# A change to a kernel

A Trainium2 kernel in Tile for eight cores. Each change is traced through the code before it is run; then its result is given, and at the end why.

## The inputs

From the reference program:

~~~python
D_MODEL = 1024
BATCH = 1
SEQ = 512
DEPTH = 1
NSA_HEADS = 16
NSA_KV_GROUPS = 4
NSA_Q_PER_GROUP = NSA_HEADS // NSA_KV_GROUPS
NSA_HEAD_DIM = 64
CMP_BLOCK = 32
CMP_STRIDE = 16
CMP_HIDDEN = 4 * NSA_HEAD_DIM
SEL_BLOCK = 64
SEL_TOPK = 8
WINDOW = 512
Q_BLOCK = 64
SSM_D_INNER = 2 * D_MODEL
SSM_HEAD_DIM = 64
SSM_HEADS = SSM_D_INNER // SSM_HEAD_DIM
SSM_GROUPS = 4
SSM_STATE = 128
SSM_CONV = 4
SSM_CHUNK = 128
FFN_HIDDEN = 2816
FFN_CONV = 3
Q_W = NSA_HEADS * NSA_HEAD_DIM
KV_W = NSA_KV_GROUPS * NSA_HEAD_DIM
NSA_GATE_W = 3 * NSA_HEADS
SSM_BC_W = SSM_GROUPS * SSM_STATE
SSM_XBC_W = SSM_D_INNER + 2 * SSM_BC_W
IN_SIZES = (Q_W, KV_W, KV_W, KV_W, KV_W, KV_W, KV_W, NSA_GATE_W, SSM_D_INNER, SSM_XBC_W, SSM_HEADS, D_MODEL, D_MODEL)
IN_W = Q_W + 6 * KV_W + NSA_GATE_W + SSM_D_INNER + SSM_XBC_W + SSM_HEADS + 2 * D_MODEL
EPS = 1e-6
NEG_INF = -1e30
kernel_name = 'hybrid_nsa_ssd_convglu_block'
~~~

## The kernel

This version passes the check below.

~~~python
import numpy as np
import ml_dtypes
import concourse.bass as bass
from concourse import mybir
from concourse.kernels.custom_comms.mesh import tile_mesh_allgather_device, tile_mesh_alltoall_device
BF = mybir.dt.bfloat16
F32 = mybir.dt.float32
AF = mybir.ActivationFunctionType
ALU = mybir.AluOpType
AX = mybir.AxisListType
NEG = -1e30
EPS = 1e-6
def input_shard_spec():
    return {}
def _consts():
    bf = ml_dtypes.bfloat16
    i = np.arange(128)
    ident = np.eye(128)
    m1 = np.where(i[None, :] > i[:, None], NEG, 0.0)
    tgt = (i[:, None] > i[None, :]).astype(float)
    tle = (i[:, None] <= i[None, :]).astype(float)
    ones = np.ones((128, 128))
    bd = (i[:, None] // 64 == i[None, :] // 64).astype(float)
    c = np.arange(32)
    t = np.arange(512)
    cend = 16 * c + 31
    vis = (t[:, None] >= cend[None, :]) & (c[None, :] < 31)
    cm1 = np.where(vis, 0.0, NEG).reshape(4, 128, 32).transpose(1, 0, 2).reshape(128, 128)
    big = np.concatenate([ident, m1, tgt, tle, ones, bd, cm1], axis=1).astype(bf)
    cm2 = np.where(vis, 0.0, NEG).T.astype(bf)
    kaug = np.zeros((32, 512 + 512 + 32))
    for r in range(3):
        kaug[r, 0:512] = t - 256
        kaug[r, 512:1024] = t - 256
        kaug[r, 1024:1056] = cend - 256
    kaug[3, 0:512] = 1.0
    kaug[4, 512:1024] = 1.0
    kaug[5, 1024:1056] = 1.0
    slq = np.zeros((8, 32, 2, 512), dtype=np.float32)
    sla = np.zeros((8, 2, 32), dtype=np.float32)
    for p in range(8):
        for h in range(2):
            s = np.float32(2.0 ** (-8.0 * (2 * p + h + 1) / 16))
            rem = float(s)
            for r in range(3):
                v = float(np.float32(rem).astype(bf))
                rem -= v
                slq[p, r, h, :] = v
                sla[p, h, r] = v
    return big, cm2, kaug.astype(bf), slq.astype(bf), sla.reshape(8, 64).astype(bf)
def kernel(tc, ins, outs):
    from contextlib import ExitStack
    nc = tc.nc
    G8 = [list(range(8))]
    sy = nc.sync
    V, A, PE, PL = nc.vector, nc.scalar, nc.tensor, nc.gpsimd
    SET_LN = "natural_log_exp_and_others"
    bigc, cm2c, kaugc, slqc, slac = _consts()
    bigd = nc.inline_tensor(bigc, name="c_big")
    cm2d = nc.inline_tensor(cm2c, name="c_cm2")
    kaugd = nc.inline_tensor(kaugc, name="c_kaug")
    slqd = nc.inline_tensor(slqc, name="c_slq")
    slad = nc.inline_tensor(slac, name="c_sla")
    w_in = ins["w_in"][0]
    gates, opener = {}, {}
    def link(d, o):
        tc.add_manual_dep(d.ins, o.ins.name, mybir.DependencyInfo(mybir.DependencyClass.Sync, mybir.DependencyReason.DATA))
    def gated(key, out, in_):
        d = sy.dma_start(out=out, in_=in_)
        if key in opener:
            link(d, opener[key])
        gates.setdefault(key, []).append(d)
    def open_gate(key, inst):
        opener[key] = inst
        for d in gates.get(key, ()):
            link(d, inst)
    g_kc, g_b, g_a = "kc", "b", "a"
    def a2a(dst, src, stream=None):
        tile_mesh_alltoall_device(tc, dst, src, "R p S f -> S p R f", replica_groups=G8, stream=stream)
    def ag(dst, src, stream=None):
        tile_mesh_allgather_device(tc, dst, src, "R p f -> S p R f", replica_groups=G8, stream=stream)
    with ExitStack() as st:
        kp = tc.keep_in_program_order
        def pre_table(name):
            kp(A.preload_act_table_set(name))
        sb = st.enter_context(tc.tile_pool(name="sb", bufs=1, side="left"))
        e1, e2 = ExitStack(), ExitStack()
        pe1 = e1.enter_context(tc.tile_pool(name="e1", bufs=1, side="left", reuse_waits="tile"))
        pe2 = e2.enter_context(tc.tile_pool(name="e2", bufs=1, side="right", reuse_waits="tile"))
        wk = e2.enter_context(tc.tile_pool(name="wk", bufs=2, side="right", reuse_waits="tile"))
        psA = st.enter_context(tc.tile_pool(name="psA", bufs=6, space=bass.MemoryType.PSUM))
        psB = st.enter_context(tc.tile_pool(name="psB", bufs=2, space=bass.MemoryType.PSUM))
        def T(shape, dt, name):
            return sb.tile(shape, dt, name=name)
        def T1(shape, dt, name):
            return pe1.tile(shape, dt, name=name)
        def T2(shape, dt, name):
            return pe2.tile(shape, dt, name=name)
        def bank(pool=psA, tag="bk"):
            return pool.tile([128, 512], F32, name="bk", tag=tag)
        xt = T1([128, 4, 1024], BF, "xt")
        xs_ap = ins["x"][0].rearrange("(t p) d -> p t d", p=128)
        cb = T([128, 7 * 128], BF, "cb")
        A.dma_start(out=cb[:, 0:128], in_=bigd[:, 0:128])
        for t in range(4):
            (sy if t % 2 else A).dma_start(out=xt[:, t, :], in_=xs_ap[:, t, :])
        ident, m1, tgt, tle, ones, bd, cm1 = [cb[:, 128 * i:128 * i + 128] for i in range(7)]
        PM = T([8, 128], BF, "PM")
        PQ = T([2, 128], BF, "PQ")
        PP = T([16, 128], BF, "PP")
        R = {"n1w": 0, "kg": 8, "qg": 9, "pe": 10}
        PC = T([5, 512], BF, "PC")
        sy.dma_start(out=PM[0:8, :], in_=ins["norm1_w"][0].rearrange("(k p) -> k p", p=128))
        psp = sy.partition_id()
        par = psp & 1
        grp2 = psp & 6
        def wload(name, segs, eng=sy):
            n = sum(s[1] for s in segs)
            w = T1([128, 8, n], BF, name)
            o = 0
            for off, c in segs:
                eng.dma_start(out=w[:, :, o:o + c],
                              in_=w_in[:, bass.ds(off, c)].rearrange("(k p) c -> p k c", p=128))
                o += c
            return w
        A.dma_start(out=cb[:, 128:896], in_=bigd[:, 128:896])
        wkk = wload("wkk", [(grp2 * 32 + 1536, 64), (grp2 * 32 + 2048, 64)])
        wq = wload("wq", [(psp * 128, 128)])
        sy.dma_start(out=PQ[0:1, :], in_=ins["nsa_k_gain"][0:1, 1:3, :].rearrange("a b d -> a (b d)"))
        for h in range(2):
            sy.dma_start(out=PQ[1:2, 64 * h:64 * h + 64], in_=ins["nsa_q_gain"][0:1, :])
        KT = [T2([96, 512], BF, "KTs"), T2([96, 512], BF, "KTw"), T2([96, 128], BF, "KTc")]
        PL.memset(KT[2][:, 32:128], 0.0)
        QT1 = T2([96, 2, 512], BF, "QT1")
        QT2 = T2([96, 2, 512], BF, "QT2")
        sy.dma_start(out=QT1[64:96, :, :], in_=slqd[bass.ds(psp, 1), :, :, :].rearrange("a r h q -> r (a h) q"))
        slab = T([128, 2, 32], BF, "slab")
        sy.dma_start(out=slab[:].rearrange("p a b -> p (a b)"), in_=slad[bass.ds(psp, 1), :].broadcast_to([128, 64]))
        wv = wload("wv", [(grp2 * 32 + 1792, 64), (grp2 * 32 + 2304, 64), (psp * 6 + 2560, 6), (psp * 4 + 7728, 4)])
        dtb = T([128, 12], BF, "dtb")
        for i, nm in enumerate(("ssm_dt_bias", "ssm_a_log", "ssm_d")):
            sy.dma_start(out=dtb[:, 4 * i:4 * i + 4], in_=ins[nm][0:1, bass.ds(psp * 4, 4)].broadcast_to([128, 4]))
        wxs = wload("wxs", [(psp * 256 + 4656, 256)])
        cwv, cbv = ins["ssm_conv_w"][0], ins["ssm_conv_b"]
        for src, r, n in ((cwv, 0, 4), (cbv, 4, 1)):
            sy.dma_start(out=PC[r:r + n, 0:256], in_=src[:, bass.ds(psp * 256, 256)])
            sy.dma_start(out=PC[r:r + n, 256:512].rearrange("r (a c) -> r a c", a=2),
                         in_=src[:, 2048:3072].rearrange("r (a c) -> r a c", a=2)[:, :, bass.ds(grp2 * 64, 128)])
        wkc = wload("wkc", [(par * 256 + grp2 * 32 + 1024, 64)])
        w1 = T1([128, 16, 256], BF, "w1")
        w2 = T1([128, 2, 64], BF, "w2")
        for cnd, a, b in ((par == 0, "cmp_wk1", "cmp_wk2"), (par == 1, "cmp_wv1", "cmp_wv2")):
            sy.dma_start(out=w1[:], in_=ins[a][0].rearrange("(j p) c -> p j c", p=128), cond=cnd)
            sy.dma_start(out=w2[:], in_=ins[b][0].rearrange("(j p) c -> p j c", p=128), cond=cnd)
        sy.dma_start(out=PP[:], in_=ins["cmp_pe_k"][0].rearrange("(j u) d -> j (u d)", u=2), cond=par == 0)
        sy.dma_start(out=PP[:], in_=ins["cmp_pe_v"][0].rearrange("(j u) d -> j (u d)", u=2), cond=par == 1)
        wB = wload("wB", [(grp2 * 64 + 6704, 128)])
        wC = wload("wC", [(grp2 * 64 + 7216, 128)])
        wz = wload("wz", [(psp * 256 + 2608, 256)])
        cm2 = T([96, 512], BF, "cm2")
        PL.memset(cm2[32:64, :], 0.0)
        PL.memset(cm2[64:96, :], 0.0)
        kcg = T([32, 64], BF, "kcg")
        wg = wload("wg", [(psp * 256 + 7760, 256)])
        xo = T([128, 1024], BF, "xo")
        PL.memset(xo[64:128, :], 0.0)
        sy.dma_start(out=xo[0:64, :], in_=ins["x"][0, bass.ds(psp * 64, 64), :])
        PM2 = T([128, 128], BF, "PM2")
        PL.memset(PM2[:], 0.0)
        R2 = {"n2w": 0, "snw": 8, "fw": 12, "fb": 30}
        sy.dma_start(out=PM2[0:8, :], in_=ins["norm2_w"][0].rearrange("(k p) -> k p", p=128))
        sy.dma_start(out=PM2[8:10, :], in_=ins["ssm_norm_w"][0, bass.ds(psp * 256, 256)].rearrange("(i p) -> i p", p=128))
        FW = (128, 128, 96)
        for gv in range(2):
            for i in range(3):
                sy.dma_start(out=PM2[12 + 9 * gv + 3 * i:15 + 9 * gv + 3 * i, 0:FW[i]],
                             in_=ins["ffn_conv_w"][0, :, bass.ds(psp * 352 + 2816 * gv + 128 * i, FW[i])])
            sy.dma_start(out=PM2[30 + 3 * gv:32 + 3 * gv, :],
                         in_=ins["ffn_conv_b"][0, bass.ds(psp * 352 + 2816 * gv, 256)].rearrange("(i p) -> i p", p=128))
            sy.dma_start(out=PM2[32 + 3 * gv:33 + 3 * gv, 0:96],
                         in_=ins["ffn_conv_b"][0:1, bass.ds(psp * 352 + 2816 * gv + 256, 96)])
        ppl = PL.partition_id()
        pdv = V.partition_id()
        pre_table(SET_LN)
        ss = T([128, 4], F32, "ss")
        mh = T([128, 4], F32, "mh")
        PL.memset(mh[:], -0.5)
        epsb = T([128, 1], F32, "epsb")
        PL.memset(epsb[:], EPS)
        onf = T([128, 128], F32, "onf")
        PL.memset(onf[:], 1.0)
        idf = T([128, 128], F32, "idf")
        V.tensor_copy(idf[:], ident)
        PMT = T([128, 128], F32, "PMT")
        PCT = T([128, 4, 8], F32, "PCT")
        hT = T1([128, 8, 512], BF, "hT")
        def tp(dst, src, n, cols=128):
            b = bank()
            bb = b[:, 0:64].bitcast(BF)[0:cols, 0:n]
            PE.transpose(bb, src, ident[0:n, 0:n])
            V.tensor_copy(dst, bb)
        def pc(name, i=0, n=1):
            return PMT[:, R[name] + i:R[name] + i + n]
        tp(PMT[:, 0:8], PM[:], 8)
        xb = [bank() for _ in range(4)]
        xv = [b[:].bitcast(BF).rearrange("p (k q) -> p k q", k=2) for b in xb]
        for t in range(4):
            for k in range(8):
                PE.transpose(xv[k // 2][:, k % 2, 128 * t:128 * t + 128], xt[:, t, 128 * k:128 * k + 128], ident)
            jk = wk.tile([128, 512], F32, name="jk", tag="jk")
            if t % 2 == 0:
                A.activation(jk[:].bitcast(BF), xt[:, t, :], AF.Square, accum_out=ss[:, t:t + 1])
            else:
                V.scalar_tensor_tensor(jk[:].bitcast(BF), xt[:, t, :], 1.0, xt[:, t, :], ALU.mult, ALU.mult, accum_out=ss[:, t:t + 1])
        rs = T([128, 4], F32, "rs")
        V.tensor_scalar(rs[:], ss[:], 1.0 / 1024, EPS, ALU.mult, ALU.add)
        PL.tensor_tensor(rs[:], rs[:], mh[:], ALU.pow)
        dg1 = wk.tile([128, 512], F32, name="jk", tag="jk")
        b = bank()
        for t in range(4):
            V.tensor_scalar(dg1[:, 128 * t:128 * t + 128], idf[:], rs[:, t:t + 1], None, ALU.mult)
            PE.matmul(b[:, 128 * t:128 * t + 128], onf[:], dg1[:, 128 * t:128 * t + 128], start=True, stop=True)
        rb = T1([128, 512], F32, "rb")
        A.copy(rb[:], b[:])
        for k in range(8):
            if k % 3 == 2:
                xw = wk.tile([128, 512], F32, name="jk", tag="jk")
                A.activation(xw[:], xv[k // 2][:, k % 2, :], AF.Copy, scale=pc("n1w", k))
                PL.tensor_tensor(hT[:, k, :], xw[:], rb[:], ALU.mult)
            else:
                V.scalar_tensor_tensor(hT[:, k, :], xv[k // 2][:, k % 2, :], pc("n1w", k), rb[:], ALU.mult, ALU.mult)
        def warm(n, rhs):
            b = bank()
            for i in range(n):
                kp(PE.matmul(b[:], ident, rhs, start=i == 0, stop=i == n - 1))
        def proj(w, c0, n=128):
            b = bank()
            for k in range(8):
                PE.matmul(b[0:n, :], w[:, k, c0:c0 + n], hT[:, k, :], start=k == 0, stop=k == 7)
            return b
        for i, (o, n) in enumerate(((0, 512), (512, 512), (1024, 32))):
            kp(A.dma_start(out=KT[i][64:96, 0:n], in_=kaugd[:, o:o + n]))
        kp(A.dma_start(out=cm2[0:32, :], in_=cm2d[:, :]))
        kp(A.dma_start(out=kcg[:], in_=ins["nsa_k_gain"][0:1, 0, :].broadcast_to([32, 64])))
        tp(PMT[:, 8:10], PQ[:], 2)
        qgs = T([128, 1], F32, "qgs")
        V.tensor_scalar(qgs[:], pc("qg"), 0.125, None, ALU.mult)
        qk = [proj(wkk, 0), proj(wq, 0)]
        for b, gain, dsts in ((qk[0], pc("kg"), (KT[0][0:64, :], KT[1][0:64, :])),
                              (qk[1], qgs[:], (QT1[0:64, 0, :], QT1[0:64, 1, :]))):
            sq = wk.tile([128, 512], BF, name="sq", tag="sq")
            A.activation(sq[:], b[:], AF.Square)
            b2 = bank(psB, "ov")
            PE.matmul(b2[:], bd, sq[:], start=True, stop=True)
            ms = wk.tile([128, 512], F32, name="ms", tag="ms")
            kp(A.activation(ms[:], b2[:], AF.Ln, scale=1.0 / 64, bias=epsb[:]))
            A.activation(ms[:], ms[:], AF.Exp, scale=-0.5)
            for h in range(2):
                s = slice(64 * h, 64 * h + 64)
                V.scalar_tensor_tensor(dsts[h], b[s, :], gain[s, :], ms[s, :], ALU.mult, ALU.mult)
        for h in range(2):
            PL.tensor_copy(QT2[0:64, h, :], QT1[0:64, h, :])
        Vt = T2([128, 4, 2, 65], BF, "Vt")
        PL.memset(Vt[:, :, :, 64:65], 1.0)
        gdt = T([128, 4, 10], F32, "gdt")
        for t in range(4):
            b = bank()
            for k in range(8):
                PE.matmul(b[:, 0:138], hT[:, k, 128 * t:128 * t + 128], wv[:, k, :], start=k == 0, stop=k == 7)
            V.tensor_copy(gdt[:, t, :], b[:, 128:138])
            V.tensor_copy(Vt[:, t, :, 0:64], b[:, 0:128].rearrange("p (a d) -> p a d", a=2))
        dtx = T([128, 4, 4], F32, "dtx")
        dta = T([128, 4, 4], F32, "dta")
        dt = T([128, 4, 4], F32, "dt")
        adt = T([128, 4, 4], F32, "adt")
        ah = T([128, 2, 16], BF, "ah")
        ahf = T([128, 2, 16], F32, "ahf")
        aneg = T([128, 4], F32, "aneg")
        dtbf = T([128, 12], F32, "dtbf")
        V.tensor_copy(dtbf[:], dtb[:])
        sd = T([128, 2], F32, "sd")
        for hh in range(2):
            PL.tensor_copy(sd[64 * hh:64 * hh + 64, :], dtbf[64 * hh:64 * hh + 64, 8 + hh:12:2])
        kp(A.activation(aneg[:], dtbf[:, 4:8], AF.Exp))
        V.tensor_tensor(dtx[:], gdt[:, :, 6:10], dtbf[:, 0:4].unsqueeze(1).broadcast_to([128, 4, 4]), ALU.add)
        kp(A.activation(dta[:], dtx[:], AF.Abs))
        A.activation(dta[:], dta[:], AF.Exp, scale=-1.0)
        kp(A.activation(dta[:], dta[:], AF.Ln, bias=1.0))
        V.scalar_tensor_tensor(dt[:], dtx[:], 0.0, dta[:], ALU.max, ALU.add)
        V.scalar_tensor_tensor(adt[:], dt[:], -1.0, aneg[:].unsqueeze(1).broadcast_to([128, 4, 4]), ALU.mult, ALU.mult)
        adf = adt[:].rearrange("p a b -> p (a b)")
        V.tensor_copy(ah[:, 0, :], adf)
        V.tensor_tensor(ah[:, 1, :], adf, ah[:, 0, :], ALU.subtract)
        V.tensor_copy(ahf[:], ah[:])
        gsg = T([128, 4, 6], F32, "gsg")
        kp(A.activation(gsg[:], gdt[:, :, 0:6], AF.Exp, scale=-1.0))
        V.tensor_scalar(gsg[:], gsg[:], 1.0, None, ALU.add)
        V.reciprocal(gsg[:], gsg[:])
        dgs = T1([128, 16, 128], BF, "dgs")
        for i in range(4):
            tp(PCT[:, i, 0:5], PC[:, 128 * i:128 * i + 128], 5)
        for i in range(4):
            for j in range(4):
                if i == 1:
                    A.activation(dgs[:, 4 * i + j, :], ident, AF.Copy, scale=PCT[:, i, j:j + 1])
                else:
                    (PL if i > 1 else V).tensor_scalar(dgs[:, 4 * i + j, :], ident, PCT[:, i, j:j + 1], None, ALU.mult)
        xT = T2([128, 4, 512], BF, "xT")
        pre = T1([128, 4, 515], BF, "pre")
        PL.memset(pre[:, :, 0:3], 0.0)
        wsrc = [(wxs, 0), (wxs, 128), (wB, 0), (wC, 0)]
        def conv(i):
            b2 = bank()
            for j in range(4):
                PE.matmul(b2[:], dgs[:, 4 * i + j, :], pre[:, i, j:j + 512], start=j == 0, stop=j == 3)
            A.activation(xT[:, i, :], b2[:], AF.Silu, bias=PCT[:, i, 4:5])
        kcv = T([32, 2, 64], BF, "kcv")
        Vc = T([96, 65], BF, "Vc")
        PL.memset(Vc[:], 0.0)
        PL.memset(Vc[0:32, 64:65], 1.0)
        kss = T([32, 2], F32, "kss")
        kcn = T([32, 64], BF, "kcn")
        def att_kc():
            open_gate(g_kc, V.tensor_copy(kcv[:], kcr[:, bass.ds(pdv & 6, 2), :]))
            V.tensor_copy(Vc[0:32, 0:64], kcv[:, 1, :])
            V.scalar_tensor_tensor(kcn[:], kcv[:, 0, :], 1.0, kcv[:, 0, :], ALU.mult, ALU.mult, accum_out=kss[:, 0:1])
            V.tensor_scalar(kss[:, 1:2], kss[:, 0:1], 1.0 / 64, EPS, ALU.mult, ALU.add)
            PL.tensor_tensor(kss[:, 1:2], kss[:, 1:2], mh[0:32, 0:1], ALU.pow)
            V.scalar_tensor_tensor(kcn[:], kcv[:, 0, :], kss[:, 1:2], kcg[:], ALU.mult, ALU.mult)
            b = bank()
            PE.transpose(b[0:64, 0:16].bitcast(BF), kcn[:], ident[0:32, 0:32])
            V.tensor_copy(KT[2][0:64, 0:32], b[0:64, 0:16].bitcast(BF))
        KO = (0, 512, 896, 1152)
        AUG = T2([128, 4, 2, 32], BF, "AUG")
        PL.tensor_copy(AUG[:], slab[:].unsqueeze(1).broadcast_to([128, 4, 2, 32]))
        PT = T2([128, 4, 1280], BF, "PT")
        PTc = T2([96, 2, 512], BF, "PTc")
        PL.memset(PTc[32:64, :, :], 0.0)
        PL.memset(PTc[64:96, :, :], 0.0)
        def att_p1c():
            b = bank()
            for h in range(2):
                for t in range(4):
                    o = b[:, 32 * (4 * h + t):32 * (4 * h + t) + 32]
                    PE.matmul(o, QT1[0:67, h, 128 * t:128 * t + 128], KT[2][0:67, 0:32], start=True, stop=False)
                    PE.matmul(o, ident, cm1[:, 32 * t:32 * t + 32], start=False, stop=True)
            for h in range(2):
                V.tensor_reduce(AUG[:, :, h, 5], b[:, 128 * h:128 * h + 128].rearrange("p (t c) -> p t c", t=4), AX.X, ALU.max, negate=True)
        def att_p1(h, br):
            for t in range(4):
                b = bank()
                PE.matmul(b[:, 0:128 * t + 128], QT1[0:67, h, 128 * t:128 * t + 128], KT[br][0:67, 0:128 * t + 128], start=True, stop=False)
                PE.matmul(b[:, 128 * t:128 * t + 128], ident, m1, start=False, stop=True)
                V.tensor_reduce(AUG[:, t, h, 3 + br:4 + br], b[:, 0:128 * t + 128], AX.X, ALU.max, negate=True)
        def att_aug(h):
            b = bank()
            bv = b[64:96, 0:256].bitcast(BF)
            for t in range(4):
                PE.transpose(bv[:, 128 * t:128 * t + 128], AUG[:, t, h, :], ident)
            V.tensor_copy(QT2[64:96, h, :], bv)
        def att_p2(h, br):
            for kt in range(4):
                w = 512 - 128 * kt
                b = bank()
                PE.matmul(b[:, 0:w], KT[br][0:70, 128 * kt:128 * kt + 128], QT2[0:70, h, 128 * kt:512], start=True, stop=False)
                PE.matmul(b[:, 0:128], m1, ident, start=False, stop=True)
                A.activation(PT[:, 2 * h + br, KO[kt]:KO[kt] + w], b[:, 0:w], AF.Exp)
        def att_p2c(h):
            b = bank()
            PE.matmul(b[:], KT[2][0:70, :], QT2[0:70, h, :], start=True, stop=False)
            PE.matmul(b[:], ident[0:96, :], cm2[:], start=False, stop=True)
            A.activation(PTc[0:32, h, :], b[0:32, :], AF.Exp)
        sna = T2([128, 8, 64], BF, "sna")
        vis0 = T([128, 1], F32, "vis0")
        V.tensor_scalar(vis0[:], cm1[:, 0:1], -1e29, None, ALU.is_gt)
        pvb, yas = [], []
        def att_pv(t):
            b = bank()
            for h in range(2):
                o = b[:, 65 * (3 * h):65 * (3 * h) + 65]
                PE.matmul(o, PTc[:, h, 128 * t:128 * t + 128], Vc[:], start=True, stop=True)
                for br in range(2):
                    o = b[:, 65 * (3 * h + 1 + br):65 * (3 * h + 1 + br) + 65]
                    for kt in range(t + 1):
                        PE.matmul(o, PT[:, 2 * h + br, KO[kt] + 128 * (t - kt):KO[kt] + 128 * (t - kt) + 128], Vt[:, kt, br, :], start=kt == 0, stop=kt == t)
            pvb.append(b)
        def att_norm(t):
            ov = pvb[t][:, 0:390].rearrange("p (i d) -> p i d", i=6)
            rc = wk.tile([128, 6], F32, name="rc", tag="rc")
            kp(V.reciprocal(rc[:], ov[:, :, 64]))
            V.tensor_tensor(rc[:], rc[:], gsg[:, t, :], ALU.mult)
            if t == 0:
                V.tensor_scalar(rc[:, 0:6:3], rc[:, 0:6:3], vis0[:], None, ALU.mult)
            tm = wk.tile([128, 6, 64], F32, name="tm", tag="tm")
            V.tensor_tensor(tm[:], ov[:, :, 0:64], rc[:].unsqueeze(2).broadcast_to([128, 6, 64]), ALU.mult)
            tv = tm[:].rearrange("p (h r) d -> p h r d", h=2)
            ya = T2([128, 2, 64], BF, f"ya{t}")
            y2 = wk.tile([128, 2, 64], F32, name="y2", tag="y2")
            V.tensor_tensor(y2[:], tv[:, :, 0, :], tv[:, :, 1, :], ALU.add)
            V.tensor_tensor(ya[:], y2[:], tv[:, :, 2, :], ALU.add)
            yas.append(ya)
        def att_out():
            b = bank(psB, "ov")
            bv = b[:, 0:256].bitcast(BF)
            for t in range(4):
                PE.transpose(bv[:, 128 * t:128 * t + 128], yas[t][:].rearrange("p a b -> p (a b)"), ident)
            open_gate(g_a, kp(A.copy(sna[:].rearrange("p s f -> p (s f)"), bv)))
        prev = T2([128, 3, 256], F32, "prev")
        prb = T2([128, 3, 256], BF, "prb")
        ysb = T2([128, 2, 512], F32, "ysb")
        def ssd_state(c):
            b = bank()
            PE.matmul(b[:, 0:256], Bt[:, c, :], xdd[:, c].rearrange("p h d -> p (h d)"), start=True, stop=True)
            if c == 0:
                V.tensor_copy(prev[:, 0, :], b[:, 0:256])
            else:
                pt = wk.tile([128, 256], F32, name="yo", tag="yo")
                PL.tensor_tensor(pt[:].rearrange("p (h d) -> p h d", h=4), prev[:, c - 1, :].rearrange("p (h d) -> p h d", h=4),
                                 ed[:, 2, c, :].unsqueeze(2).broadcast_to([128, 4, 64]), ALU.mult)
                V.tensor_tensor(prev[:, c, :], pt[:], b[:, 0:256], ALU.add)
            PL.tensor_copy(prb[:, c, :], prev[:, c, :])
        mts = []
        sgs = []
        def ssd_sg(c):
            sg = T2([128, 2, 4, 128], BF, f"sg{c}") if c < 3 else sgs[0]
            PL.tensor_tensor(sg[:, 0], tle.unsqueeze(1).broadcast_to([128, 4, 128]),
                             ah[:, 0, 4 * c:4 * c + 4].unsqueeze(2).broadcast_to([128, 4, 128]), ALU.mult)
            for h in range(4):
                V.tensor_scalar(sg[:, 1, h, :], tle, ahf[:, 1, 4 * c + h:4 * c + h + 1], None, ALU.mult)
            sgs.append(sg)
        cbms = []
        def ssd_cb(c):
            cs = slice(128 * c, 128 * c + 128)
            b2 = bank()
            PE.matmul(b2[:, 0:128], xT[:, 2, cs], xT[:, 3, cs], start=True, stop=True)
            cbm = T2([128, 128], BF, f"cbm{c}")
            V.tensor_tensor(cbm[:], b2[:, 0:128], tle, ALU.mult)
            cbms.append(cbm)
        def ssd_a(c):
            sg, cbm = sgs[c], cbms[c]
            b = bank()
            for q in (1, 0):
                PE.matmul(b[:], tgt, sg[:, q].rearrange("p h l -> p (h l)"), start=q == 1, stop=q == 0)
            dc = wk.tile([128, 4, 128], BF, name="dc", tag="dc")
            A.activation(dc[:].rearrange("p h l -> p (h l)"), b[:], AF.Exp)
            mt = T2([128, 4, 128], BF, f"mt{c}")
            V.tensor_tensor(mt[:], dc[:], cbm[:].unsqueeze(1).broadcast_to([128, 4, 128]), ALU.mult)
            mts.append(mt)
        ycs = []
        def ssd_b(c):
            cs = slice(128 * c, 128 * c + 128)
            mt = mts[c]
            b3 = bank()
            for h in range(4):
                PE.matmul(b3[:, 64 * h:64 * h + 64], mt[:, h, :], xd[:, c, h, :], start=True, stop=True)
            yc = T2([128, 256], BF, f"yc{c}")
            if c:
                PE.matmul(b3[:, 256:512], xT[:, 3, cs], prb[:, c - 1, :], start=True, stop=True)
                yo = wk.tile([128, 256], F32, name="yo", tag="yo")
                V.tensor_tensor(yo[:].rearrange("p (h d) -> p h d", h=4), b3[:, 256:512].rearrange("p (h d) -> p h d", h=4),
                                ed[:, 0, c, :].unsqueeze(2).broadcast_to([128, 4, 64]), ALU.mult)
                V.tensor_tensor(yc[:], yo[:], b3[:, 0:256], ALU.add)
            else:
                V.tensor_copy(yc[:], b3[:, 0:256])
            ycs.append(yc)
        def ssd_b2(c):
            cs = slice(128 * c, 128 * c + 128)
            yc = ycs[c]
            b4 = bank()
            bv = b4[:, 0:128].bitcast(BF).rearrange("p (i l) -> p i l", i=2)
            for i in range(2):
                PE.transpose(bv[:, i, :], yc[:, 128 * i:128 * i + 128], ident)
            for i in range(2):
                V.scalar_tensor_tensor(ysb[:, i, cs], xT[:, i, cs], sd[:, i:i + 1], bv[:, i, :], ALU.mult, ALU.add)
        X2 = T1([128, 16, 32], BF, "X2")
        kcr = T([32, 8, 64], BF, "kcr")
        def compress_in():
            b = bank()
            for u in range(2):
                for k in range(8):
                    PE.matmul(b[64 * u:64 * u + 64, 0:256], wkc[:, k, :], hT[:, k, u::2], start=k == 0, stop=k == 7)
            bv = b[:, 0:256].rearrange("p (c j) -> p j c", j=8)
            V.tensor_copy(X2[:, 0:8, 0:31], bv[:, :, 0:31])
            V.tensor_copy(X2[:, 8:16, 0:31], bv[:, :, 1:32])
            tp(PMT[:, 10:26], PP[:], 16)
            V.tensor_copy(X2[:, :, 31], pc("pe", 0, 16))
        hibs = []
        def compress_mlp():
            b = bank()
            for hb in range(2):
                for j in range(16):
                    PE.matmul(b[:, 32 * hb:32 * hb + 32], w1[:, j, 128 * hb:128 * hb + 128], X2[:, j, :], start=j == 0, stop=j == 15)
            hid = T([128, 2, 32], F32, "hid")
            hie = T([128, 2, 32], F32, "hie")
            hib = T([128, 2, 32], BF, "hib")
            bv = b[:, 0:64].rearrange("p (a c) -> p a c", a=2)
            hpe = T([128, 2], F32, "hpe")
            V.tensor_copy(hpe[:], bv[:, :, 31])
            V.tensor_tensor(hid[:], bv, hpe[:].unsqueeze(2).broadcast_to([128, 2, 32]), ALU.add)
            A.activation(hib[:], hid[:], AF.Silu)
            hibs.append(hib)
        def compress_out():
            hib = hibs[0]
            b = bank()
            for hb in range(2):
                PE.matmul(b[0:32, 0:64], hib[:, hb, :], w2[:, hb, :], start=hb == 0, stop=hb == 1)
            kcs = T([32, 64], BF, "kcs")
            V.tensor_copy(kcs[:], b[0:32, 0:64])
            ag(kcr[:], kcs[:], stream="s0")
        def xproj(i):
            b = proj(*wsrc[i])
            (V.tensor_copy if i % 2 else A.copy)(pre[:, i, 3:515], b[:])
        gs = T2([128, 8, 2, 64], BF, "gs")
        def gproj(i):
            b = proj(wg, 128 * i)
            A.copy(gs[:, :, i, :], b[:].rearrange("p (s f) -> p s f", s=8))
        xproj(0)
        att_p1(0, 0)
        xproj(1)
        b = bank()
        for i, m in enumerate((tle, tgt, ones)):
            for q in range(2):
                PE.matmul(b[:, 16 * i:16 * i + 16], m, ah[:, q, :], start=q == 0, stop=q == 1)
        ed = T2([128, 3, 4, 4], F32, "ed")
        A.activation(ed[:].rearrange("p a b c -> p (a b c)"), b[:, 0:48], AF.Exp)
        pre_table("silu_and_others")
        conv(0)
        compress_in()
        att_p1(0, 1)
        xproj(2)
        conv(1)
        compress_mlp()
        ssd_sg(0)
        xproj(3)
        conv(2)
        compress_out()
        conv(3)
        att_p1(1, 0)
        ssd_sg(1)
        PMT2 = T([128, 128], F32, "PMT2")
        b = bank()
        bb = b[:, 0:64].bitcast(BF)
        PE.transpose(bb, PM2[:], ident)
        V.tensor_copy(PMT2[:], bb)
        def pc2(name, i=0, n=1):
            return PMT2[:, R2[name] + i:R2[name] + i + n]
        xd = T2([128, 4, 4, 64], BF, "xd")
        xdd = T2([128, 3, 4, 64], BF, "xdd")
        Bt = T2([128, 3, 128], BF, "Bt")
        for c in range(4):
            cs = slice(128 * c, 128 * c + 128)
            b = bank()
            bv = b[:, 0:192].bitcast(BF)
            for i in range(3 if c < 3 else 2):
                PE.transpose(bv[:, 128 * i:128 * i + 128], xT[:, i, cs], ident)
            V.tensor_tensor(xd[:, c], bv[:, 0:256].rearrange("p (h d) -> p h d", h=4),
                            dt[:, c, :].unsqueeze(2).broadcast_to([128, 4, 64]), ALU.mult)
            if c < 3:
                A.copy(Bt[:, c, :], bv[:, 256:384])
                PL.tensor_tensor(xdd[:, c], xd[:, c], ed[:, 1, c, :].unsqueeze(2).broadcast_to([128, 4, 64]), ALU.mult)
        ssd_cb(0)
        ssd_cb(1)
        zs = T2([128, 2, 512], BF, "zs")
        b = proj(wz, 0)
        A.activation(zs[:, 0, :], b[:], AF.Silu)
        ssd_cb(2)
        ssd_cb(3)
        att_kc()
        b = proj(wz, 128)
        kp(A.activation(zs[:, 1, :], b[:], AF.Silu))
        pre_table(SET_LN)
        att_p1c()
        ssd_state(0)
        ssd_a(0)
        att_p1(1, 1)
        ssd_sg(2)
        ssd_state(1)
        ssd_a(1)
        ssd_state(2)
        att_aug(0)
        att_aug(1)
        ssd_sg(3)
        ssd_a(2)
        gproj(0)
        ssd_b(0)
        att_p2(0, 0)
        ssd_b(1)
        ssd_a(3)
        ssd_b2(0)
        gproj(1)
        gr = T([128, 8, 2, 64], BF, "gr")
        a2a(gr[:].rearrange("p r a f -> p r (a f)"), gs[:].rearrange("p r a f -> p r (a f)"), stream="s1")
        wpb = T([128, 16, 1024], BF, "wpb")
        for c in range(8):
            gated(g_kc, out=wpb[:, 2 * c:2 * c + 2, :],
                         in_=ins["w_proj_b"][0, 256 * c:256 * c + 256, :].rearrange("(k p) c -> p k c", p=128))
        wpa = T([128, 8, 1024], BF, "wpa")
        for c in range(4):
            gated(g_kc, out=wpa[:, 2 * c:2 * c + 2, :],
                         in_=ins["w_proj_a"][0, 256 * c:256 * c + 256, :].rearrange("(k p) c -> p k c", p=128))
        e1.close()
        pl1 = st.enter_context(tc.tile_pool(name="l1", bufs=1, side="left", reuse_waits="tile"))
        wo = pl1.tile([128, 8, 1024], BF, name="wo")
        for c in range(4):
            gated(g_b, out=wo[:, 2 * c:2 * c + 2, :],
                         in_=ins["w_out"][0, 256 * c:256 * c + 256, :].rearrange("(k p) c -> p k c", p=128))
        wu = pl1.tile([128, 8, 2, 352], BF, name="wu")
        for c in range(2):
            for gv in range(2):
                gated(g_a, out=wu[:, 4 * c:4 * c + 4, gv, :],
                             in_=ins["ffn_w_up"][0, 512 * c:512 * c + 512, bass.ds(psp * 352 + 2816 * gv, 352)].rearrange("(k p) c -> p k c", p=128))
        wd = pl1.tile([128, 3, 1024], BF, name="wd")
        for i in range(3):
            gated(g_a, out=wd[0:FW[i], i, :], in_=ins["ffn_w_down"][0, bass.ds(psp * 352 + 128 * i, FW[i]), :])
        ssd_b(2)
        ssd_b2(1)
        att_p2(1, 0)
        ssd_b(3)
        ssd_b2(2)
        att_p2(0, 1)
        att_p2c(0)
        ssd_b2(3)
        yz = ysb
        yq = T2([128, 2, 512], BF, "yq")
        snb = T2([128, 8, 3, 64], BF, "snb")
        b = bank(psB, "ov")
        for i in range(2):
            PL.tensor_tensor(yz[:, i, :], ysb[:, i, :], zs[:, i, :], ALU.mult) if i else V.tensor_tensor(yz[:, i, :], ysb[:, i, :], zs[:, i, :], ALU.mult)
            A.activation(yq[:, i, :], yz[:, i, :], AF.Square)
            PE.matmul(b[:], ones, yq[:, i, :], start=i == 0, stop=i == 1)
            V.tensor_scalar(snb[:, :, 1 + i - 1, :], yz[:, i, :].rearrange("p (s f) -> p s f", s=8), pc2("snw", i), None, ALU.mult)
        open_gate(g_b, A.copy(snb[:, :, 2, :], b[:].rearrange("p (s f) -> p s f", s=8)))
        rcb = T([128, 8, 3, 64], BF, "rcb")
        a2a(rcb[:].rearrange("p r a f -> p r (a f)"), snb[:].rearrange("p r a f -> p r (a f)"), stream="s0")
        att_p2(1, 1)
        att_p2c(1)
        grf = gr[:].rearrange("p r a f -> p (r a f)")
        ges = [wk.tile([128, 512], F32, name="jk", tag="jk") for c in range(2)]
        for c in range(2):
            kp(A.activation(ges[c][:], grf[:, 512 * c:512 * c + 512], AF.Exp, scale=-1.0))
        for c in range(2):
            kp(A.activation(ges[c][:], ges[c][:], AF.Ln, bias=1.0))
        for t in range(4):
            att_pv(t)
        att_norm(0)
        sq4 = T([128, 4, 64], F32, "sq4")
        rv = rcb[:, :, 2, :].rearrange("p (g u) f -> p g u f", u=2)
        kp(V.tensor_tensor(sq4[:], rv[:, :, 0, :], rv[:, :, 1, :], ALU.add))
        kp(A.activation(sq4[:], sq4[:], AF.Ln, scale=1.0 / 512, bias=epsb[:]))
        kp(A.activation(sq4[:], sq4[:], AF.Exp, scale=-0.5))
        for c in (1, 0):
            kp(A.activation(grf[:, 512 * c:512 * c + 512], ges[c][:], AF.Exp, scale=-1.0))
        yn = T([128, 8, 2, 64], BF, "yn")
        att_norm(1)
        for g in range(4):
            kp((PL if g == 3 else V).tensor_tensor(yn[:, 2 * g:2 * g + 2], rcb[:, 2 * g:2 * g + 2, 0:2, :],
                            sq4[:, g, :].unsqueeze(1).unsqueeze(1).broadcast_to([128, 2, 2, 64]), ALU.mult))
        att_norm(2)
        att_norm(3)
        att_out()
        rca = T([128, 8, 64], BF, "rca")
        a2a(rca[:], sna[:], stream="s1")
        e2.close()
        pf = st.enter_context(tc.tile_pool(name="pf", bufs=1, side="right", reuse_waits="tile"))
        def TF(shape, dt, name):
            return pf.tile(shape, dt, name=name)
        fdg = TF([128, 6, 128], BF, "fdg")
        for gv in range(2):
            for j in range(3):
                PL.tensor_scalar(fdg[:, 3 * gv + j, :], ident, pc2("fw", 9 * gv + 6 + j), None, ALU.mult)
        ma = TF([128, 512], F32, "ma")
        mb = TF([128, 512], F32, "mb")
        mg = TF([128, 8, 64], BF, "mg")
        mgf = mg[:].rearrange("p a f -> p (a f)")
        bhs = []
        for w, nk, rhs in ((wpb, 16, lambda k: yn[:, k // 2, k % 2, :]), (wpa, 8, lambda k: rca[:, k, :])):
            for hf in range(2):
                bh = bank()
                for jj in range(4):
                    j = 4 * hf + jj
                    for k in range(nk):
                        PE.matmul(bh[:, 64 * jj:64 * jj + 64], w[:, k, 128 * j:128 * j + 128], rhs(k), start=k == 0, stop=k == nk - 1)
                bhs.append(bh)
        for n in range(4):
            hf = n % 2
            cs = slice(256 * hf, 256 * hf + 256)
            if n < 2:
                V.tensor_tensor(mb[:, cs], bhs[n][:, 0:256], grf[:, 512 + 256 * hf:768 + 256 * hf], ALU.mult)
            else:
                V.tensor_tensor(ma[:, cs], bhs[n][:, 0:256], grf[:, cs], ALU.mult)
                V.tensor_tensor(mgf[:, cs], ma[:, cs], mb[:, cs], ALU.add)
        x2 = TF([128, 8, 64], F32, "x2")
        x2q = TF([128, 8, 64], BF, "x2q")
        x2w = TF([128, 8, 64], F32, "x2w")
        for hf in range(2):
            b = bank()
            for jj in range(4):
                j = 4 * hf + jj
                PE.matmul(b[:, 64 * jj:64 * jj + 64], xo[:, 128 * j:128 * j + 128], ident[:, 0:64], start=True, stop=False)
                for k in range(8):
                    PE.matmul(b[:, 64 * jj:64 * jj + 64], wo[:, k, 128 * j:128 * j + 128], mg[:, k, :], start=False, stop=k == 7)
            hs = slice(4 * hf, 4 * hf + 4)
            bv = b[:, 0:256].rearrange("p (a f) -> p a f", a=4)
            A.activation(x2q[:, hs, :], bv, AF.Square)
            V.tensor_tensor(x2w[:, hs, :], bv, pc2("n2w", 4 * hf, 4).unsqueeze(2).broadcast_to([128, 4, 64]), ALU.mult)
            A.copy(x2[:, hs, :], bv)
        b = bank()
        for k in range(8):
            PE.matmul(b[:, 0:64], ones, x2q[:, k, :], start=k == 0, stop=k == 7)
        warm(9, x2q[:].rearrange("p a f -> p (a f)"))
        r2 = TF([128, 64], F32, "r2")
        A.activation(r2[:], b[:, 0:64], AF.Ln, scale=1.0 / 1024, bias=epsb[:])
        A.activation(r2[:], r2[:], AF.Exp, scale=-0.5)
        pre_table("silu_and_others")
        h2 = [TF([128, 4, 64], BF, f"h2{c}") for c in range(2)]
        h2a = [TF([128, 8, 4, 64], BF, f"h2a{c}") for c in range(2)]
        for c in range(2):
            V.tensor_tensor(h2[c][:], x2w[:, 4 * c:4 * c + 4, :], r2[:].unsqueeze(1).broadcast_to([128, 4, 64]), ALU.mult)
            ag(h2a[c][:].rearrange("p r k f -> p r (k f)"), h2[c][:].rearrange("p k f -> p (k f)"), stream=f"s{c}")
        x2b = TF([128, 2, 8, 64], BF, "x2b")
        V.tensor_copy(x2b[:, 0], x2[:])
        V.tensor_tensor(x2b[:, 1], x2[:], x2b[:, 0], ALU.subtract)
        fpre = TF([128, 2, 514], BF, "fpre")
        PL.memset(fpre[:, :, 0:2], 0.0)
        act = TF([128, 3, 512], BF, "act")
        ub = {}
        def up(n, c):
            i, gv = n // 2, n % 2
            w = FW[i]
            if n not in ub:
                ub[n] = bank()
            for k in range(4):
                PE.matmul(ub[n][0:w, :].rearrange("p (r f) -> p r f", r=8), wu[:, 4 * c + k, gv, 128 * i:128 * i + w],
                          h2a[c][:, :, k, :], start=c == 0 and k == 0, stop=c == 1 and k == 3)
        def fconv_dve(n):
            i, gv = n // 2, n % 2
            fwc = lambda j: pc2("fw", 9 * gv + 3 * i + j)
            t = TF([128, 512], F32, f"fc{n}")
            A.activation(t[:], ub[n][:], AF.Identity, scale=fwc(2), bias=pc2("fb", 3 * gv + i))
            V.scalar_tensor_tensor(t[:, 1:512], ub[n][:, 0:511], fwc(1), t[:, 1:512], ALU.mult, ALU.add)
            V.scalar_tensor_tensor(t[:, 2:512], ub[n][:, 0:510], fwc(0), t[:, 2:512], ALU.mult, ALU.add)
            return t
        for c in range(2):
            for n in range(2):
                up(n, c)
        for n in range(2, 4):
            for c in range(2):
                up(n, c)
        for i in range(2):
            tg = fconv_dve(2 * i)
            sg = TF([128, 512], BF, f"fs{i}")
            A.activation(sg[:], tg[:], AF.Silu)
            tv = fconv_dve(2 * i + 1)
            V.tensor_tensor(act[:, i, :], tv[:], sg[:], ALU.mult)
        for n in range(4, 6):
            for c in range(2):
                up(n, c)
            (A.copy if n == 4 else V.tensor_copy)(fpre[0:96, n - 4, 2:514], ub[n][0:96, :])
        cps = []
        for gv in range(2):
            b2 = bank(psB, "ov")
            for j in range(3):
                PE.matmul(b2[0:96, :], fdg[0:96, 3 * gv + j, 0:96], fpre[0:96, gv, j:j + 512], start=j == 0, stop=j == 2)
            cps.append(b2)
        sg = TF([128, 512], BF, "fs2")
        A.activation(sg[0:96, :], cps[0][0:96, :], AF.Silu, bias=pc2("fb", 2)[0:96, :])
        V.scalar_tensor_tensor(act[0:96, 2, :], cps[1][0:96, :], pc2("fb", 5)[0:96, :], sg[0:96, :], ALU.add, ALU.mult)
        dsn = [TF([128, 8, 4, 64], BF, f"dsn{c}") for c in range(2)]
        drc = [TF([128, 8, 4, 64], BF, f"drc{c}") for c in range(2)]
        fin = [TF([128, 8, 256], BF, f"fin{c}") for c in range(2)]
        fo = [TF([128, 256], BF, f"fo{c}") for c in range(2)]
        for c in range(2):
            for jj in range(4):
                j = 4 * c + jj
                b = bank()
                for i in range(3):
                    PE.matmul(b[:], wd[0:FW[i], i, 128 * j:128 * j + 128], act[0:FW[i], i, :], start=i == 0, stop=i == 2)
                (A.copy if jj % 2 else V.tensor_copy)(dsn[c][:, :, jj, :], b[:].rearrange("p (s f) -> p s f", s=8))
            a2a(drc[c][:].rearrange("p r a f -> p r (a f)"), dsn[c][:].rearrange("p r a f -> p r (a f)"), stream=f"s{c}")
        for c in range(2):
            b = bank()
            for jj in range(2):
                o = [b[64 * hh:64 * hh + 64, 128 * jj:128 * jj + 128] for hh in range(2)]
                for q in range(2):
                    for hh in range(2):
                        PE.matmul(o[hh], x2b[:, q, 4 * c + 2 * hh + jj, :], ident, start=q == 0, stop=False)
                for r in range(8):
                    for hh in range(2):
                        PE.matmul(o[hh], drc[c][:, r, 2 * hh + jj, :], ident, start=False, stop=r == 7)
            V.tensor_copy(fo[c][:], b[:, 0:256])
            ag(fin[c][:], fo[c][:], stream=f"s{c}")
            ov = outs[0][0].rearrange("(r p) c -> p r c", p=64)
            for hh in range(2):
                o = 512 * c + 256 * hh
                (sy if hh else A).dma_start(out=ov[:, :, o:o + 256], in_=fin[c][64 * hh:64 * hh + 64, :, :])
~~~

## The check

Each version is built for the chip and then run in the instruction-level simulator with its race detector on. The run must end, and the outputs must be finite and agree with the reference within bounds. A version can fail by a data race, a semaphore race, a deadlock, NaN or inf, wrong values, a read of memory that it has not written, or a refusal by the build. The simulator fills memory that was never written with NaN and refuses most reads of bytes that still belong to an earlier tile. Tile gives a tile its slot at its first write; tiles of one tag take their slots in the order in which the code first writes them, while other ready work may be reordered; a deadlock over slots is found when the kernel is built.

## Change 1, to the kernel above

~~~diff
--- before.py
+++ after.py
@@ -101,9 +101,11 @@
         xt = T1([128, 4, 1024], BF, "xt")
         xs_ap = ins["x"][0].rearrange("(t p) d -> p t d", p=128)
         cb = T([128, 7 * 128], BF, "cb")
-        A.dma_start(out=cb[:, 0:128], in_=bigd[:, 0:128])
+        pre_table(SET_LN)
         for t in range(4):
-            (sy if t % 2 else A).dma_start(out=xt[:, t, :], in_=xs_ap[:, t, :])
+            sy.dma_start(out=xt[:, t, :], in_=xs_ap[:, t, :])
+            if t == 0:
+                sy.dma_start(out=cb[:, 0:128], in_=bigd[:, 0:128])
         ident, m1, tgt, tle, ones, bd, cm1 = [cb[:, 128 * i:128 * i + 128] for i in range(7)]
         PM = T([8, 128], BF, "PM")
         PQ = T([2, 128], BF, "PQ")
@@ -136,16 +138,18 @@
         sy.dma_start(out=QT1[64:96, :, :], in_=slqd[bass.ds(psp, 1), :, :, :].rearrange("a r h q -> r (a h) q"))
         slab = T([128, 2, 32], BF, "slab")
         sy.dma_start(out=slab[:].rearrange("p a b -> p (a b)"), in_=slad[bass.ds(psp, 1), :].broadcast_to([128, 64]))
-        wv = wload("wv", [(grp2 * 32 + 1792, 64), (grp2 * 32 + 2304, 64), (psp * 6 + 2560, 6), (psp * 4 + 7728, 4)])
+        wxs = wload("wxs", [(psp * 256 + 4656, 256)])
         dtb = T([128, 12], BF, "dtb")
         for i, nm in enumerate(("ssm_dt_bias", "ssm_a_log", "ssm_d")):
             sy.dma_start(out=dtb[:, 4 * i:4 * i + 4], in_=ins[nm][0:1, bass.ds(psp * 4, 4)].broadcast_to([128, 4]))
-        wxs = wload("wxs", [(psp * 256 + 4656, 256)])
         cwv, cbv = ins["ssm_conv_w"][0], ins["ssm_conv_b"]
         for src, r, n in ((cwv, 0, 4), (cbv, 4, 1)):
             sy.dma_start(out=PC[r:r + n, 0:256], in_=src[:, bass.ds(psp * 256, 256)])
             sy.dma_start(out=PC[r:r + n, 256:512].rearrange("r (a c) -> r a c", a=2),
                          in_=src[:, 2048:3072].rearrange("r (a c) -> r a c", a=2)[:, :, bass.ds(grp2 * 64, 128)])
+        wv = wload("wv", [(grp2 * 32 + 1792, 64), (grp2 * 32 + 2304, 64), (psp * 6 + 2560, 6), (psp * 4 + 7728, 4)])
+        wB = wload("wB", [(grp2 * 64 + 6704, 128)])
+        wC = wload("wC", [(grp2 * 64 + 7216, 128)])
         wkc = wload("wkc", [(par * 256 + grp2 * 32 + 1024, 64)])
         w1 = T1([128, 16, 256], BF, "w1")
         w2 = T1([128, 2, 64], BF, "w2")
@@ -154,8 +158,6 @@
             sy.dma_start(out=w2[:], in_=ins[b][0].rearrange("(j p) c -> p j c", p=128), cond=cnd)
         sy.dma_start(out=PP[:], in_=ins["cmp_pe_k"][0].rearrange("(j u) d -> j (u d)", u=2), cond=par == 0)
         sy.dma_start(out=PP[:], in_=ins["cmp_pe_v"][0].rearrange("(j u) d -> j (u d)", u=2), cond=par == 1)
-        wB = wload("wB", [(grp2 * 64 + 6704, 128)])
-        wC = wload("wC", [(grp2 * 64 + 7216, 128)])
         wz = wload("wz", [(psp * 256 + 2608, 256)])
         cm2 = T([96, 512], BF, "cm2")
         PL.memset(cm2[32:64, :], 0.0)
@@ -181,7 +183,6 @@
                          in_=ins["ffn_conv_b"][0:1, bass.ds(psp * 352 + 2816 * gv + 256, 96)])
         ppl = PL.partition_id()
         pdv = V.partition_id()
-        pre_table(SET_LN)
         ss = T([128, 4], F32, "ss")
         mh = T([128, 4], F32, "mh")
         PL.memset(mh[:], -0.5)
@@ -194,6 +195,10 @@
         PMT = T([128, 128], F32, "PMT")
         PCT = T([128, 4, 8], F32, "PCT")
         hT = T1([128, 8, 512], BF, "hT")
+        V.memset(hT[:, 7, :], 0.0)
+        b = bank(psB, "ov")
+        for i in range(7):
+            PE.matmul(b[:], hT[:, 7, 0:128], hT[:, 7, :], start=i == 0, stop=i == 6)
         def tp(dst, src, n, cols=128):
             b = bank()
             bb = b[:, 0:64].bitcast(BF)[0:cols, 0:n]
@@ -213,22 +218,23 @@
             else:
                 V.scalar_tensor_tensor(jk[:].bitcast(BF), xt[:, t, :], 1.0, xt[:, t, :], ALU.mult, ALU.mult, accum_out=ss[:, t:t + 1])
         rs = T([128, 4], F32, "rs")
-        V.tensor_scalar(rs[:], ss[:], 1.0 / 1024, EPS, ALU.mult, ALU.add)
-        PL.tensor_tensor(rs[:], rs[:], mh[:], ALU.pow)
+        vv = T([128, 4], F32, "vv")
+        for k in range(8):
+            if k % 2:
+                A.activation(hT[:, k, :], xv[k // 2][:, k % 2, :], AF.Copy, scale=pc("n1w", k))
+            else:
+                V.tensor_scalar(hT[:, k, :], xv[k // 2][:, k % 2, :], pc("n1w", k), None, ALU.mult)
+        V.tensor_scalar(vv[:], ss[:], 1.0 / 1024, EPS, ALU.mult, ALU.add)
+        PL.tensor_tensor(rs[:], vv[:], mh[:], ALU.pow)
+        dgv = T1([128, 4, 128], BF, "dgv")
         dg1 = wk.tile([128, 512], F32, name="jk", tag="jk")
         b = bank()
         for t in range(4):
-            V.tensor_scalar(dg1[:, 128 * t:128 * t + 128], idf[:], rs[:, t:t + 1], None, ALU.mult)
+            V.tensor_scalar(dgv[:, t, :], ident, vv[:, t:t + 1], 64.0 * EPS, ALU.mult, ALU.mult)
+            PL.tensor_scalar(dg1[:, 128 * t:128 * t + 128], idf[:], rs[:, t:t + 1], None, ALU.mult)
             PE.matmul(b[:, 128 * t:128 * t + 128], onf[:], dg1[:, 128 * t:128 * t + 128], start=True, stop=True)
-        rb = T1([128, 512], F32, "rb")
+        rb = T([128, 512], F32, "rb")
         A.copy(rb[:], b[:])
-        for k in range(8):
-            if k % 3 == 2:
-                xw = wk.tile([128, 512], F32, name="jk", tag="jk")
-                A.activation(xw[:], xv[k // 2][:, k % 2, :], AF.Copy, scale=pc("n1w", k))
-                PL.tensor_tensor(hT[:, k, :], xw[:], rb[:], ALU.mult)
-            else:
-                V.scalar_tensor_tensor(hT[:, k, :], xv[k // 2][:, k % 2, :], pc("n1w", k), rb[:], ALU.mult, ALU.mult)
         def warm(n, rhs):
             b = bank()
             for i in range(n):
@@ -251,15 +257,25 @@
             sq = wk.tile([128, 512], BF, name="sq", tag="sq")
             A.activation(sq[:], b[:], AF.Square)
             b2 = bank(psB, "ov")
-            PE.matmul(b2[:], bd, sq[:], start=True, stop=True)
+            PE.matmul(b2[:], bd, sq[:], start=True, stop=False)
+            for t in range(4):
+                PE.matmul(b2[:, 128 * t:128 * t + 128], ones, dgv[:, t, :], start=False, stop=True)
             ms = wk.tile([128, 512], F32, name="ms", tag="ms")
-            kp(A.activation(ms[:], b2[:], AF.Ln, scale=1.0 / 64, bias=epsb[:]))
+            kp(A.activation(ms[:], b2[:], AF.Ln, scale=1.0 / 64))
             A.activation(ms[:], ms[:], AF.Exp, scale=-0.5)
             for h in range(2):
                 s = slice(64 * h, 64 * h + 64)
                 V.scalar_tensor_tensor(dsts[h], b[s, :], gain[s, :], ms[s, :], ALU.mult, ALU.mult)
         for h in range(2):
             PL.tensor_copy(QT2[0:64, h, :], QT1[0:64, h, :])
+        pre = T1([128, 4, 515], BF, "pre")
+        PL.memset(pre[:, :, 0:3], 0.0)
+        wsrc = [(wxs, 0), (wxs, 128), (wB, 0), (wC, 0)]
+        def xproj(i):
+            b = proj(*wsrc[i])
+            V.tensor_tensor(pre[:, i, 3:515], b[:], rb[:], ALU.mult)
+        xproj(0)
+        xproj(1)
         Vt = T2([128, 4, 2, 65], BF, "Vt")
         PL.memset(Vt[:, :, :, 64:65], 1.0)
         gdt = T([128, 4, 10], F32, "gdt")
@@ -267,8 +283,8 @@
             b = bank()
             for k in range(8):
                 PE.matmul(b[:, 0:138], hT[:, k, 128 * t:128 * t + 128], wv[:, k, :], start=k == 0, stop=k == 7)
-            V.tensor_copy(gdt[:, t, :], b[:, 128:138])
-            V.tensor_copy(Vt[:, t, :, 0:64], b[:, 0:128].rearrange("p (a d) -> p a d", a=2))
+            V.tensor_scalar(gdt[:, t, :], b[:, 128:138], rs[:, t:t + 1], None, ALU.mult)
+            V.tensor_scalar(Vt[:, t, :, 0:64], b[:, 0:128].rearrange("p (a d) -> p a d", a=2), rs[:, t:t + 1], None, ALU.mult)
         dtx = T([128, 4, 4], F32, "dtx")
         dta = T([128, 4, 4], F32, "dta")
         dt = T([128, 4, 4], F32, "dt")
@@ -306,9 +322,6 @@
                 else:
                     (PL if i > 1 else V).tensor_scalar(dgs[:, 4 * i + j, :], ident, PCT[:, i, j:j + 1], None, ALU.mult)
         xT = T2([128, 4, 512], BF, "xT")
-        pre = T1([128, 4, 515], BF, "pre")
-        PL.memset(pre[:, :, 0:3], 0.0)
-        wsrc = [(wxs, 0), (wxs, 128), (wB, 0), (wC, 0)]
         def conv(i):
             b2 = bank()
             for j in range(4):
@@ -479,7 +492,11 @@
             for u in range(2):
                 for k in range(8):
                     PE.matmul(b[64 * u:64 * u + 64, 0:256], wkc[:, k, :], hT[:, k, u::2], start=k == 0, stop=k == 7)
-            bv = b[:, 0:256].rearrange("p (c j) -> p j c", j=8)
+            ktm = T1([128, 256], BF, "ktm")
+            for u in range(2):
+                us = slice(64 * u, 64 * u + 64)
+                V.tensor_tensor(ktm[us, :], b[us, 0:256], rb[us, u::2], ALU.mult)
+            bv = ktm[:].rearrange("p (c j) -> p j c", j=8)
             V.tensor_copy(X2[:, 0:8, 0:31], bv[:, :, 0:31])
             V.tensor_copy(X2[:, 8:16, 0:31], bv[:, :, 1:32])
             tp(PMT[:, 10:26], PP[:], 16)
@@ -507,16 +524,11 @@
             kcs = T([32, 64], BF, "kcs")
             V.tensor_copy(kcs[:], b[0:32, 0:64])
             ag(kcr[:], kcs[:], stream="s0")
-        def xproj(i):
-            b = proj(*wsrc[i])
-            (V.tensor_copy if i % 2 else A.copy)(pre[:, i, 3:515], b[:])
         gs = T2([128, 8, 2, 64], BF, "gs")
         def gproj(i):
             b = proj(wg, 128 * i)
-            A.copy(gs[:, :, i, :], b[:].rearrange("p (s f) -> p s f", s=8))
-        xproj(0)
+            V.tensor_tensor(gs[:, :, i, :], b[:].rearrange("p (s f) -> p s f", s=8), rb[:].rearrange("p (s f) -> p s f", s=8), ALU.mult)
         att_p1(0, 0)
-        xproj(1)
         b = bank()
         for i, m in enumerate((tle, tgt, ones)):
             for q in range(2):
@@ -562,12 +574,16 @@
         ssd_cb(1)
         zs = T2([128, 2, 512], BF, "zs")
         b = proj(wz, 0)
-        A.activation(zs[:, 0, :], b[:], AF.Silu)
+        zt = wk.tile([128, 512], F32, name="jk", tag="jk")
+        V.tensor_tensor(zt[:], b[:], rb[:], ALU.mult)
+        A.activation(zs[:, 0, :], zt[:], AF.Silu)
         ssd_cb(2)
         ssd_cb(3)
         att_kc()
         b = proj(wz, 128)
-        kp(A.activation(zs[:, 1, :], b[:], AF.Silu))
+        zt = wk.tile([128, 512], F32, name="jk", tag="jk")
+        V.tensor_tensor(zt[:], b[:], rb[:], ALU.mult)
+        kp(A.activation(zs[:, 1, :], zt[:], AF.Silu))
         pre_table(SET_LN)
         att_p1c()
         ssd_state(0)
~~~

### Trace

1. The diff in order.
 - `pre_table(SET_LN)` moves ahead of the input loads; `xt` and `cb[:, 0:128]` load on `sy` only.
 - The loads of `wxs`, `wv`, `wB` and `wC` change order; names and shapes stay.
 - New `V.memset(hT[:, 7, :])` and seven matmuls into a psB "ov" bank.
 - `hT` becomes x times `n1w`, without the row factor. New `vv` [128,4] F32 (sb) and `dgv` [128,4,128] BF (e1). `rb` moves from e1 to sb, and the two `xw` tiles (tag "jk") go.
 - The q/k norm bank gets four extra matmuls, and its Ln loses `bias=epsb[:]`.
 - `pre`, `wsrc` and `xproj` move up; `xproj(0)` and `xproj(1)` run before the `wv` loop. `gdt` and `Vt` are scaled by `rs`.
 - `compress_in` goes through new `ktm` [128,256] BF (e1). `gproj` multiplies by `rb`. The two `wz` projections pass through `zt` (tag "jk").

2. Is the early table load usable, and is every `cb` byte still written? `pre_table` is defined directly after `kp`, before the new call. `cb[:, 0:128]` is written by `sy` after the t=0 load, and columns 128:896 by the unchanged `A.dma_start`. The four `xt[:, t, :]` loads cover t=0..3. Tile orders reads after DMA completion. Between the load and the first Ln come Square and Copy, as before. Closed.

3. The weight loads: each is a separate T1 tile keyed by name, and `wxs`, `wB` and `wC` are defined before `wsrc` is built. Conditional loads of `w1`, `w2` and `PP` are unchanged. Closed.

4. Can the warm-up matmuls read NaN or hold a slot? `V.memset(hT[:, 7, :], 0.0)` writes 512 columns; operands are `hT[:, 7, 0:128]` and `hT[:, 7, :]`, all inside. The output is [128,512] F32, one bank, start at i=0 and stop at i=6. Nobody reads it, so its release follows the seventh matmul. psB has two slots: warm-up takes one, q's and k's `b2` take the other and this one again after release. The later `A.activation(hT[:, 7, :], ...)` is a tracked write after read. No cycle.

5. Do the psA slots cycle at the start? `tp(PMT[:, 0:8], ...)` takes one bank and `xb` four; the `dg1` product takes one more. `hT` needs only `xv` and `pc("n1w", k)`, so `xb` is released without waiting for `rs`. With six slots the `qk` banks follow. The two early `xproj` banks are read by a Vector multiply needing `rb`, itself dependent only on the `dg1` bank. Closed.

6. Are the "jk" slots safe? First-write order is jk t=0..3, `dg1`, `zt`, `zt`, then `ges` twice; bufs is 2. t=0 and t=2 share one slot, then `dg1`; t=1 and t=3 share the other, then the first `zt`. The second `zt` follows `dg1`, whose readers are four early matmuls. `ges` follow the two Silu reads. No tile waits on a later one.

7. Does the algebra hold? With hT' = x·w and r = rs, the old projection equals r times the new one. For q/k, the old result is r·q/sqrt(r²·mean(q²)+EPS) = q/sqrt(mean(q²)+EPS/r²), and 1/r² = `vv`. For t=0, `ones`ᵀ·`dgv[:, 0, :]` puts 64·EPS·vv[n] in column n on every partition; scale 1/64 gives EPS·vv. Columns 128t:128t+128 for t=0..3 cover all 512. The rounding of `dgv` to BF affects only the small epsilon term.

8. Do the extra matmuls accumulate? The `bd` matmul with start=True clears the bank's bits and sets all 512 columns; each following one has start=False and, by these bits, adds. The Trainium skill's PSUM page states that a matmul without `first_mm` adds where the bit is set. No other group opens in that bank. Ln without bias sees a positive sum, so no NaN.

9. Other scalings. In the `wv` loop rows are tokens 128t+p, and `rs[:, t:t+1]` is exactly that token's factor, for t=0 through t=3. `xproj`, `gproj` and `zt` have tokens along the free axis, matching `rb`. Every hT consumer is thus covered: `wkk`, `wq`, `wv`, `wxs`, `wB`, `wC`, `wkc`, `wg`, `wz`.

10. `compress_in`: for u=0, b[0:64, 0:256] holds tokens 0,2,..510 and `rb[0:64, 0::2]` has 256 of them; for u=1, partitions 64:128 and tokens 1,3,..511. `ktm` is fully written before `bv`, with c=32 and j=8. The slices 0:31 and 1:32 of `bv` stay inside. One PSUM and one SBUF operand start on the same partition. Closed.

11. Operand legality. Pool touches only SBUF in `dg1[...] = idf * rs` and the pow; Vector takes at most one PSUM tensor in each new line. `dgv` mixes a pointer scalar with an immediate, which the Trainium skill's DVE scalar-operands page covers: an instruction immediate is fp32 whatever the other scalar's dtype. `A.activation` reads PSUM and writes SBUF.

12. Space, bytes per partition, tiles padded to 32 B. sb: small tiles through `PMT2` 12800 including the never-written `hie` (256), `gr` 2048, `wpb` 32768, `wpa` 16384, `rcb` 3072, `sq4` 1024, `yn` 2048, `rca` 1024: 71168; now plus `rb` 2048 and `vv` 32: 73248. e1: 57792 without `rb`, plus `dgv` 1024 and `ktm` 512: 59328. e2: 62176, wk: 2·9248 = 18496. Sum 213248, against 224−16 = 208 KiB = 212992. Does it overflow by 256? `hie` is never written, and a slot is given at first write, so it claims none: 212992, exactly the limit. Besides, `rcb`, `sq4`, `yn` and `rca` (7168 bytes) are first written after `e1.close()`, when l1 needs only 33792 of e1's bytes; whether sb may use that room is not shown. `pf` and l1 are smaller than what they replace. The sum does not show a refusal, but it leaves no margin.

13. Lifetimes: `rb` sits in sb, so its late reads in `gproj(1)` outlive nothing; `ktm` and `dgv` are last read before `e1.close()`, and Tile tracks releases per tile.

14. Weighing: values, slots and bits all close. The riskiest new access is the start=False accumulation onto the norm bank, where `PE.matmul(b2[:], bd, sq[:], start=True, stop=False)` covers the whole bank. The remaining risk is space at the limit, which would be a build refusal. The forecast is that the version passes.

Verdict before the run: it passes the check (chance of passing: 72 in 100).

### Result

The version was refused by the build.

~~~text
ValueError: Not enough space for pool "wk" with 18.0625 kb per partition, max_allocated=0 in MemoryType.SB. There was 17.65625 kb per partition left
Pool allocated at kernel.py:107
~~~

## Why change 1 failed

Another version passed the same check. Against the failing version:

~~~diff
--- before.py
+++ after.py
@@ -226,7 +226,7 @@
                 V.tensor_scalar(hT[:, k, :], xv[k // 2][:, k % 2, :], pc("n1w", k), None, ALU.mult)
         V.tensor_scalar(vv[:], ss[:], 1.0 / 1024, EPS, ALU.mult, ALU.add)
         PL.tensor_tensor(rs[:], vv[:], mh[:], ALU.pow)
-        dgv = T1([128, 4, 128], BF, "dgv")
+        dgv = xt[:, 0, 0:512].rearrange("p (t c) -> p t c", t=4)
         dg1 = wk.tile([128, 512], F32, name="jk", tag="jk")
         b = bank()
         for t in range(4):
@@ -259,7 +259,7 @@
             b2 = bank(psB, "ov")
             PE.matmul(b2[:], bd, sq[:], start=True, stop=False)
             for t in range(4):
-                PE.matmul(b2[:, 128 * t:128 * t + 128], ones, dgv[:, t, :], start=False, stop=True)
+                PE.matmul(b2[:, 128 * t:128 * t + 128], ones, dgv[:, t, :], start=False, stop=t == 3)
             ms = wk.tile([128, 512], F32, name="ms", tag="ms")
             kp(A.activation(ms[:], b2[:], AF.Ln, scale=1.0 / 64))
             A.activation(ms[:], ms[:], AF.Exp, scale=-0.5)
@@ -492,11 +492,11 @@
             for u in range(2):
                 for k in range(8):
                     PE.matmul(b[64 * u:64 * u + 64, 0:256], wkc[:, k, :], hT[:, k, u::2], start=k == 0, stop=k == 7)
-            ktm = T1([128, 256], BF, "ktm")
+            ktm = wk.tile([128, 512], BF, name="sq", tag="sq")
             for u in range(2):
                 us = slice(64 * u, 64 * u + 64)
-                V.tensor_tensor(ktm[us, :], b[us, 0:256], rb[us, u::2], ALU.mult)
-            bv = ktm[:].rearrange("p (c j) -> p j c", j=8)
+                V.tensor_tensor(ktm[us, 0:256], b[us, 0:256], rb[us, u::2], ALU.mult)
+            bv = ktm[:, 0:256].rearrange("p (c j) -> p j c", j=8)
             V.tensor_copy(X2[:, 0:8, 0:31], bv[:, :, 0:31])
             V.tensor_copy(X2[:, 8:16, 0:31], bv[:, :, 1:32])
             tp(PMT[:, 10:26], PP[:], 16)
~~~

The build sizes the pools against one partition's bytes, and "wk" no longer fits. "wk" needs 9248 bytes per slot set, twice: 18496, the message's 18.0625 kb. The message leaves 17.65625 kb, or 18080 bytes, so it is 416 short.

By a recount of the printed shapes, with tiles padded to 32 bytes, the passing kernel holds 71168 (sb), 59840 (e1) and 62176 (e2), 193184 before "wk". Change 1 adds `dgv = T1([128, 4, 128], BF, "dgv")` (1024), `ktm = T1([128, 256], BF, "ktm")` (512) and `vv` (32): 1568 in all. `rb` only moves from e1 to sb. The sum before "wk" becomes 194752. Adding the 18080 left gives a budget of 212832 if every declared tile counts; the passing kernel then had 1152 to spare, and 1568 exceeds that by exactly 416.

The rule comes from the message; the arithmetic from the code. In the repair, `dgv = xt[:, 0, 0:512]...` reuses the input tile, and `ktm = wk.tile(..., tag="sq")` reuses a 1024-byte slot that "wk" already has. That removes 1536 bytes and leaves 1120, a real cure. By the same sum either edit alone would fit; not run.

On a chip. The build refuses this version, so no program exists and nothing reaches a chip.

The trace in hindsight. Step 12 went wrong. Its pool totals recount correctly, and its sum of 213248 already exceeded the 212992 it compared against. It then escaped by "`hie` is never written, and a slot is given at first write, so it claims none". That slot rule concerns when a tile receives a slot; nothing printed says that it shrinks the size a pool reserves. Without that subtraction the overflow stood on the page.

The limit was also taken as exact, though the SBUF page says "≈208 KiB usable". The message implies 212832 if `hie` counts, 160 bytes less; what holds those bytes is not printed. Landing "exactly the limit" was therefore a warning, and the remark that late sb tiles might use e1's room rested on nothing shown.

Before the run, the two new `T1` names, 1536 bytes in an SBUF that by the trace's own figures had 1312 bytes left before the change, pointed to a refusal by the build. Step 14 named a build refusal over space as the remaining risk, but ranked it below a pass.

To carry over. When a change adds pool tiles to a nearly full SBUF, sum the largest padded tile of every declared tag, times its bufs, over the pools open at the same time, and treat the SBUF page's "≈208 KiB" as approximate; a total at or above it forecasts a refusal, and an unwritten tile should not be subtracted to make it fit.
